# A change to a kernel

A Trainium2 kernel in Tile. Each change is traced through the code before it is run; then its result is given, and at the end why.

## The inputs

From the reference program:

~~~python
D_MODEL = 1024
BATCH = 1
SEQ = 1024
DEPTH = 1
PLE_DIM = 256
LRU_WIDTH = D_MODEL
LRU_BLOCKS = 8
LRU_BLOCK = LRU_WIDTH // LRU_BLOCKS
CONV_WIDTH = 4
LRU_C = 8.0
GLA_HEADS = 4
GLA_DK = D_MODEL // 2 // GLA_HEADS
GLA_DV = D_MODEL // GLA_HEADS
GLA_GATE_RANK = 16
GLA_TAU = 16.0
GLA_CHUNK = 64
PEER_HEADS = 8
PEER_KEYS = 128
PEER_EXPERTS = PEER_KEYS * PEER_KEYS
PEER_TOPK = 16
PEER_QDIM = 128
PEER_HALF = PEER_QDIM // 2
PEER_TOKEN_BLOCK = 128
DN_ALPHA = (2.0 * DEPTH) ** 0.25
DN_BETA = (8.0 * DEPTH) ** -0.25
LN_EPS = 1e-5
RMS_EPS = 1e-6
IN_SPLITS = (LRU_WIDTH, LRU_WIDTH, GLA_HEADS * GLA_DK, GLA_HEADS * GLA_DK,
             GLA_HEADS * GLA_DV, GLA_HEADS * GLA_DV, GLA_GATE_RANK, D_MODEL, D_MODEL)
IN_WIDTH = sum(IN_SPLITS)
kernel_name = "hawk_gla_peer_deepnorm_hybrid"
_first_inputs = setup_inputs
~~~

The reference program's inputs, by name, type and shape:

~~~text
x: float32 [1, 1024, 1024]
p: float32 [1, 1, 1024, 256]
w_in: float32 [1, 1024, 7184]
conv_w: float32 [1, 4, 1024]
conv_b: float32 [1, 1024]
lru_wr: float32 [1, 8, 128, 128]
lru_br: float32 [1, 8, 128]
lru_wi: float32 [1, 8, 128, 128]
lru_bi: float32 [1, 8, 128]
lru_lambda: float32 [1, 1024]
gla_wf2: float32 [1, 16, 512]
gla_bf: float32 [1, 512]
gla_norm_g: float32 [1, 1024]
w_out: float32 [1, 1024, 1024]
ln1_g: float32 [1, 1024]
ln1_b: float32 [1, 1024]
peer_wq: float32 [1, 1024, 1024]
peer_subkeys: float32 [1, 8, 2, 128, 64]
peer_u: float32 [1, 16384, 1024]
peer_v: float32 [1, 16384, 1024]
ple_gate_w: float32 [1, 1024, 1024]
ple_proj_w: float32 [1, 256, 1024]
ln2_g: float32 [1, 1024]
ln2_b: float32 [1, 1024]
~~~

## The kernel

This version passes the check below. Parts that the changes do not touch are left out, as marked.

~~~python
from contextlib import ExitStack
import concourse.bass as bass
import concourse.tile as tile
from concourse import mybir
from concourse.masks import make_identity
from concourse._compat import with_exitstack
F32 = mybir.dt.float32
F32R = mybir.dt.float32r
BF16 = mybir.dt.bfloat16
I32 = mybir.dt.int32
U32 = mybir.dt.uint32
AF = mybir.ActivationFunctionType
ALU = mybir.AluOpType
AX = mybir.AxisListType
PSUM = bass.MemoryType.PSUM
P = 128
T = 1024
D = 1024
KD = D // P
HT = 512
UT = 256
NH = T // HT
TT = HT // P
HEADS = 8
TOPK = 16
NSEL = HEADS * TOPK
KEYS = 128
ALPHA = 2.0 ** 0.25
LN_EPS = 1e-5
RMS_EPS = 1e-6
# ... lines 31 to 36 stand in the diff
    nc = tc.nc
# ... lines 38 to 59 stand in the diff
    make_identity(nc, ident)
    ones = mconst.tile([P, 1], F32, name="ones")
    nc.vector.memset(ones, 1.0)
    zeros_bf = mconst.tile([P, P], BF16, name="zeros_bf")
# ... lines 64 to 68 left out
    conv_w = load("conv_w", a["conv_w"], [P, 8, 4])
    conv_b = load("conv_b", a["conv_b"], [P, 8])
# ... lines 71 to 73 left out
    gla_bf = load("gla_bf", a["gla_bf"], [P, 4])
# ... lines 75 to 77 left out
    subk = load("subkeys", a["subkeys"], [P, HEADS, KEYS])
    nc.vector.tensor_scalar(gla_g, gla_g, 0.5, None, op0=ALU.mult)
    def row_bcast(t, src):
        nc.sync.dma_start(t, bass.AP(tensor=src.tensor, offset=src.offset, ap=[[0, P], [1, D]]))
# ... lines 82 to 88 stand in the diff
    j32i = mconst.tile([P, 1], I32, name="j32i")
    nc.vector.tensor_single_scalar(j32i, jcol, 31, op=ALU.bitwise_and)
    irow = mconst.tile([P, 32], I32, name="irow")
# ... lines 92 to 115 left out
    c4 = mconst.tile([P, 8], F32, name="c4")
# ... lines 117 to 120 left out
    nc.scalar.activation(e0, e0, AF.Exp, scale=-1.0)
# ... lines 122 to 126 left out
    for n in (15, 13, 11, 9, 7, 5, 3, 1):
        nc.vector.tensor_mul(e2, e2, e1)
        nc.vector.tensor_scalar(e2, e2, 1.0 / n, None, op0=ALU.add)
    nc.vector.scalar_tensor_tensor(e2, e2, 2.0, e0, op0=ALU.mult, op1=ALU.mult)
# ... lines 131 to 140 stand in the diff
    def mm3(o, wh, wl, xh, xl, first, last):
        nc.tensor.matmul(o, wh, xh, start=first, stop=False)
        nc.tensor.matmul(o, wh, xl, start=False, stop=False)
        nc.tensor.matmul(o, wl, xh, start=False, stop=last)
    def weights(src, name, shape):
        raw = wpool.tile(shape, F32, name=f"raw_{name}", tag="wraw")
        nc.sync.dma_start(raw, src)
        h = wpool.tile(shape, F32R, name=f"wh_{name}", tag="wh")
        l = wpool.tile(shape, F32R, name=f"wl_{name}", tag="wl")
        split(h, l, raw)
        return h, l
    def matT(src, X, name):
        wh, wl = weights(src, name, [P, KD, P])
# ... lines 154 to 160 stand in the diff
        kk = kd // n
        W = [weights(src[:, j * kk:(j + 1) * kk], name, [P, kk, 256]) for j in range(n)]
        for c in range(TT):
# ... lines 164 to 172 stand in the diff
    nc.vector.memset(h_last, 0.0)
    S = []
    for h in range(4):
        s_t = mconst.tile([P, 256], F32, name=f"S{h}")
        nc.vector.memset(s_t, 0.0)
        S.append(s_t)
    def lru_block(hf, n, X, m):
        zx = lru.tile([P, 3 + HT], F32, name="zx")
# ... lines 181 to 225 stand in the diff
        split(wh, wl, wfl)
        o = pz("pfl")
        for k in range(KD):
            mm3(o[:16], wh[:, k], wl[:, k], X[0][:, k], X[1][:, k], k == 0, k == KD - 1)
        fl = gla.tile([16, HT], F32, name="fl")
        nc.scalar.activation(fl, o[:16], AF.Copy)
        return fl
    def gla_head(hf, h, X, fl, m):
        o = pz("pf")
        nc.tensor.matmul(o, wf2[:, h * P:(h + 1) * P], fl, start=True, stop=True)
# ... lines 236 to 249 stand in the diff
        o = matT(a["w_z"][20 + h], X, "zk")
        k_ = gla.tile([P, HT], F32, name="k_")
        nc.scalar.activation(k_, o, AF.Copy)
# ... lines 253 to 266 stand in the diff
        pb = pz("pb")
        for c in range(TT):
            nc.tensor.matmul(pb[:, c * P:(c + 1) * P], rn[:, c:c + 1].to_broadcast([P, P]), ident, start=True, stop=True)
# ... lines 270 to 275 stand in the diff
            tr = gla.tile([P, HT], F32, name="tr")
            nc.scalar.activation(tr, o, AF.Tanh, scale=0.5)
            nc.vector.scalar_tensor_tensor(tr, tr, 1.0, o, op0=ALU.add, op1=ALU.mult)
            nc.vector.tensor_mul(oT[:, e], oT[:, e], tr)
            o = matT(a["w_z"][48 + n], X, "gb")
            tb = gla.tile([P, HT], F32, name="tb", tag="tr")
# ... lines 282 to 309 stand in the diff
            else:
                nc.vector.tensor_mul(Qv[:, :, 0, :], Qv[:, :, 0, :], Pv[:, :, 1, s - 1:s].to_broadcast([P, nb, s]))
            nc.vector.tensor_mul(Pv[:, :, 1, :], Pv[:, :, 1, :], Pv[:, :, 0, s - 1:s].to_broadcast([P, nb, s]))
# ... lines 313 to 323 stand in the diff
            nc.tensor.matmul(A[0:64, 64:128], ks[64][:, c, :], qs[64][:, c, :], start=False, stop=False,
                             skip_group_check=True)
            for b in range(2):
                nc.tensor.matmul(A[64 * b:64 * b + 32, 64 * b + 32:64 * b + 64], ks[32][:, 2 * c + b, :],
                                 qs[32][:, 2 * c + b, :], start=False, stop=b == 1, skip_group_check=True)
            for n, s in enumerate((16, 8, 4, 2, 1, 0)):
                kk = ks[s] if s else k_
                qq = qs[s] if s else q
                for b in range(4):
                    bs = slice(c * P + 32 * b, c * P + 32 * b + 32)
                    nc.tensor.matmul(B[32 * b:32 * b + 32, n, :], kk[:, bs], qq[:, bs], start=True, stop=True,
                                     skip_group_check=True)
            Bm = gla.tile([P, 6, 32], F32, name="Bm")
            nc.vector.tensor_mul(Bm, B, lmask)
            Dg = gla.tile([P, 32], F32, name="Dg")
            nc.vector.tensor_reduce(Dg, Bm.rearrange("p l i -> p i l"), axis=AX.X, op=ALU.add)
            AT = gla.tile([P, 4, 32], F32, name="AT", bufs=2)
# ... lines 341 to 363 stand in the diff
        return h, l
    def mixer(hf):
        X = act_split("x")
        for k in range(KD):
            raw = wpool.tile([P, HT], F32, name="xraw", tag="wraw")
            nc.sync.dma_start(raw, a["xT"][:, k, hf * HT:(hf + 1) * HT])
            split(X[0][:, k], X[1][:, k], raw)
# ... lines 371 to 379 stand in the diff
    def layer_norm(y, o, g, b, w):
        st = small.tile([P, 2, 6], F32, name=f"st{w}")
        for j in range(2):
# ... lines 383 to 385 left out
        rs = small.tile([P, 1], F32, name=f"rs{w}")
        nc.scalar.activation(rs, mv[:, 1:2], AF.Sqrt, bias=eps_l)
        nc.vector.reciprocal(rs, rs)
# ... lines 389 to 395 stand in the diff
            nc.vector.scalar_tensor_tensor(M[1][:, k], m[:, k], 0.5, M[0][:, k], op0=ALU.mult, op1=ALU.subtract)
        y = gla.tile([P, TT, D], F32, name="y", tag="m")
        for c in range(TT):
            t0 = hf * HT + c * P
            nc.sync.dma_start(y[:, c], a["x"][t0:t0 + P])
        for j in range(4):
# ... lines 402 to 408 stand in the diff
        for c in range(TT):
            layer_norm(y[:, c], y[:, c], ln1_g, ln1_b, 1)
            nc.sync.dma_start(x1_d[hf * TT + c], y[:, c])
            for k4 in range(2):
                o = pz("pt")
                for k in range(4):
                    kk = 4 * k4 + k
# ... lines 416 to 420 left out
        for h in range(HEADS):
# ... lines 422 to 424 left out
            sc = gla.tile([P, TT, 256], F32, name="sc_st", tag="v")
            o = [pz(f"psc{hp}") for hp in range(2)]
            for c in range(TT):
                ts = slice(c * P, (c + 1) * P)
                for hp in range(2):
                    pp = slice(64 * hp, 64 * hp + 64)
                    nc.tensor.matmul(o[hp][:, ts], qh[pp, ts], subk[pp, h], start=True, stop=True)
            for hp in range(2):
# ... lines 433 to 528 stand in the diff
        for s in range(NSEL):
            ug = gath.tile([P, D], F32, name="ug", tag="rows")
# ... lines 531 to 562 stand in the diff
        bt = gath.tile([P, D], F32, name="bt", tag="rows")
        nc.sync.dma_start(bt, base_d[ti])
        for e in range(2):
            es = slice(e * 512, (e + 1) * 512)
# ... lines 567 to 597 stand in the diff
                nc.sync.dma_start(raw, src)
                h = d_p.tile(shape, F32R, name=f"{name}h")
                l = d_p.tile(shape, F32R, name=f"{name}l")
                split(h, l, raw)
                return h, l
            def load_g(g):
                G = []
# ... lines 605 to 609 left out
            def hidden(g, i, G):
                o = hps.tile([P, HT], F32, name="ph", tag="h")
# ... lines 612 to 617 left out
                for q in range(2):
                    wq = w[:, 256 * q:256 * q + 256].rearrange("p (b t) -> p b t", t=16)
                    nc.vector.tensor_mul(wq, wq, G[q][:, :, i])
# ... lines 621 to 626 stand in the diff
                o = [vps.tile([P, 512], F32, name=f"pv{c}", tag="v") for c in range(TT)]
                for i in range(8):
                    r = (8 * g + i) * P
                    vh, vl = split_d(a["peer_v"][r:r + P, es], "v", [P, 512])
# ... lines 631 to 636 stand in the diff
                    else:
                        nc.vector.tensor_add(acc[c][:, es], acc[c][:, es], o[c])
            G = load_g(0)
            W = [hidden(0, i, G) for i in range(8)]
            for g in range(NG):
                value(g, W, 0)
                Wn = []
                if g + 1 < NG:
                    G = load_g(g + 1)
                    Wn += [hidden(g + 1, i, G) for i in range(RING - 8)]
                value(g, W, 1)
# ... lines 648 to 665 stand in the diff
    def cols(w, n):
        k = w.shape[0] // P
# ... lines 668 to 674 left out
    o["w_flow"] = c(w[:, 5120:5136].reshape(KD, P, 16).transpose(1, 0, 2))
    o["conv_w"] = c(g["conv_w"][0].reshape(4, 8, P).transpose(2, 1, 0))
    for n in ("conv_b", "lru_br", "lru_bi", "lru_lambda", "gla_norm_g"):
# ... lines 678 to 685 stand in the diff
    o["ple_proj_w"] = cols(g["ple_proj_w"][0], 4)
    o["peer_wq"] = cols(g["peer_wq"][0], 8)
# ... lines 688 to 711 left out
~~~

## The check

Each version is built for the chip and then run in the instruction-level simulator with its race detector on. The run must end, and the outputs must be finite and agree with the reference within bounds. A version can fail by a data race, a semaphore race, a deadlock, NaN or inf, wrong values, a read of memory that it has not written, or a refusal by the build. The simulator fills memory that was never written with NaN and refuses most reads of bytes that still belong to an earlier tile. Tile gives a tile its slot at its first write; tiles of one tag take their slots in the order in which the code first writes them, while other ready work may be reordered; a deadlock over slots is found when the kernel is built. The race detector takes semaphore waits and drains, with what follows from them, as order. Queue order serves between TensorE's matmuls and transposes, except in the row-tile case below; on another engine it does not order a compute instruction's write after an earlier compute instruction's read, whatever the distance. It also counts as data races, when nothing orders them, two engines on one PSUM bank and 32-partition quadrant, reads included; two matmuls from different row tiles of one tiling mode into one bank and quadrant; and two Pool instructions in which different Q7 cores both read or both write the same 16 partitions, the cores being counted from each operand's start partition. A wait on an engine's compute instruction covers its earlier compute instructions. Most reads of SBUF or PSUM bytes last written under another tensor's name are refused, padding included.

## Change 1, to the kernel above

~~~diff
--- before.py
+++ after.py
@@ -31,6 +31,11 @@
 NEG = -3.0e38
 ROWS = 6
 RING = 10
+RATE = (0.8, 0.4, 0.4, 1.0)
+GT = (0, 1, 6, 7)
+DT = (4, 5, 2, 3)
+DT_AT = ((2,), (3,), (), (), ())
+ORDER = "GABGAGAGBGAGBGBGG"
 LEVELS = (1, 2, 4, 8, 16, 32, 64)
 @with_exitstack
 def kernel_body(ctx: ExitStack, tc: tile.TileContext, a: dict, out: bass.AP, tap=None):
@@ -38,22 +43,25 @@
     const = ctx.enter_context(tc.tile_pool(name="const", bufs=1))
     acts = ctx.enter_context(tc.tile_pool(name="acts", bufs=1))
     peer = ctx.enter_context(tc.tile_pool(name="peer", bufs=1))
-    keep = ctx.enter_context(tc.tile_pool(name="keep", bufs=4))
+    keep = ctx.enter_context(tc.tile_pool(name="keep", bufs=3))
+    rt = ctx.enter_context(tc.tile_pool(name="rt", bufs=1))
     small = ctx.enter_context(tc.tile_pool(name="small", bufs=2))
     gath = ctx.enter_context(tc.tile_pool(name="gath", bufs=ROWS))
     ps_f = ctx.enter_context(tc.tile_pool(name="ps_f", bufs=1, space=PSUM))
     dram = ctx.enter_context(tc.tile_pool(name="dram", bufs=1, space=bass.MemoryType.DRAM))
     mctx = ctx.enter_context(ExitStack())
+    gla = mctx.enter_context(tc.tile_pool(name="gla", bufs=1))
+    wpool = mctx.enter_context(tc.tile_pool(name="wpool", bufs=2))
     mconst = mctx.enter_context(tc.tile_pool(name="mconst", bufs=1))
-    wpool = mctx.enter_context(tc.tile_pool(name="wpool", bufs=2))
-    lru = mctx.enter_context(tc.tile_pool(name="lru", bufs=1))
-    gla = mctx.enter_context(tc.tile_pool(name="gla", bufs=1))
-    rt = mctx.enter_context(tc.tile_pool(name="rt", bufs=1))
     ps = mctx.enter_context(tc.tile_pool(name="ps", bufs=1, space=PSUM))
+    lctx = mctx.enter_context(ExitStack())
+    lru = lctx.enter_context(tc.tile_pool(name="lru", bufs=2))
+    psg = lctx.enter_context(tc.tile_pool(name="psg", bufs=1, space=PSUM))
     x1_d = dram.tile([T // P, P, D], F32, name="x1_d")
     base_d = dram.tile([T // P, P, D], F32, name="base_d")
     g_d = dram.tile([KEYS // 8, P, HT // 16, 8, 16], F32, name="g_d")
     sc_d = dram.tile([T // P, P, HEADS, 2 * KEYS], F32, name="sc_d")
+    xs_d = dram.tile([2, P, KD, HT // 2], F32, name="xs_d")
     def pz(name):
         return ps.tile([P, 512], F32, name=name, tag="pz", bufs=3)
     ident = const.tile([P, P], F32, name="ident")
@@ -82,7 +90,7 @@
         return t
     iota128 = const.tile([P, P], F32, name="iota128")
     nc.gpsimd.iota(iota128, pattern=[[1, P]], base=0, channel_multiplier=0, allow_small_or_imprecise_dtypes=True)
-    iota16 = mconst.tile([P, TOPK], F32, name="iota16")
+    iota16 = const.tile([P, TOPK], F32, name="iota16")
     nc.gpsimd.iota(iota16, pattern=[[1, TOPK]], base=0, channel_multiplier=0, allow_small_or_imprecise_dtypes=True)
     jcol = mconst.tile([P, 1], I32, name="jcol")
     nc.gpsimd.iota(jcol, pattern=[[0, 1]], base=0, channel_multiplier=1)
@@ -131,10 +139,39 @@
     nc.vector.tensor_scalar(c4, lam, -1.0, 0.0, op0=ALU.mult, op1=ALU.max)
     nc.vector.tensor_add(c4, c4, e2)
     nc.vector.tensor_scalar(c4, c4, 4.0, None, op0=ALU.mult)
+    nz = mconst.tile([P, 8], F32, name="nz")
+    nc.vector.tensor_scalar(nz, c4, -2.0, None, op0=ALU.mult)
+    half = mconst.tile([P, 1], F32, name="half")
+    nc.vector.memset(half, 0.5)
+    minus1 = mconst.tile([P, 1], F32, name="minus1")
+    nc.vector.memset(minus1, -1.0)
+    ngla_bf = mconst.tile([P, 4], F32, name="ngla_bf")
+    nc.vector.tensor_scalar(ngla_bf, gla_bf, -1.0, None, op0=ALU.mult)
+    QS, KS = {}, {}
+    for lv in (1, 2, 4, 8, 16):
+        QS[lv] = mconst.tile([P, UT], F32, name=f"qs{lv}")
+        nc.gpsimd.memset(QS[lv], 0.0)
+        if lv > 1:
+            KS[lv] = mconst.tile([P, UT], F32, name=f"ks{lv}")
+            nc.gpsimd.memset(KS[lv], 0.0)
     eps_r = mconst.tile([P, 1], F32, name="eps_r")
     nc.vector.memset(eps_r, RMS_EPS)
     eps_l = const.tile([P, 1], F32, name="eps_l")
     nc.vector.memset(eps_l, LN_EPS)
+    flow = {"it": None, "credit": 0.0, "rate": 0.0, "routing": False, "scored": 0}
+    def pump(t):
+        if flow["it"] is None:
+            return
+        flow["credit"] += t * flow["rate"]
+        while flow["credit"] > 0:
+            x = next(flow["it"], None)
+            if x is None:
+                flow["it"] = None
+                return
+            if x < 0:
+                flow["credit"] = 0.0
+                return
+            flow["credit"] -= x
     def split(h, l, src):
         nc.scalar.activation(h, src, AF.Copy)
         nc.vector.tensor_tensor(l, src, h, op=ALU.subtract)
@@ -154,7 +191,10 @@
         o = pz(f"p{name}")
         for k in range(KD):
             mm3(o, wh[:, k], wl[:, k], X[0][:, k], X[1][:, k], k == 0, k == KD - 1)
+        pump(5.2)
         return o
+    def rows(X):
+        return [[x[:, k] for k in range(KD)] for x in X]
     def mat(src, X, name, kd, done):
         o = [pz(f"p{name}{c}").rearrange("p (c e) -> p c e", c=2) for c in range(TT // 2)]
         n = max(kd // 4, 1)
@@ -164,9 +204,10 @@
             ts = slice(c * P, (c + 1) * P)
             for k in range(kd):
                 wh, wl = W[k // kk]
-                mm3(o[c // 2][:, c % 2], X[0][:, k, ts], X[1][:, k, ts], wh[:, k % kk], wl[:, k % kk],
+                mm3(o[c // 2][:, c % 2], X[0][k][:, ts], X[1][k][:, ts], wh[:, k % kk], wl[:, k % kk],
                     k == 0, k == kd - 1)
             done(c, o[c // 2][:, c % 2])
+            pump(0.33 * kd)
     conv_tail = mconst.tile([P, 8, 3], F32, name="conv_tail")
     nc.vector.memset(conv_tail, 0.0)
     h_last = mconst.tile([P, 8], F32, name="h_last")
@@ -181,45 +222,50 @@
         nc.vector.tensor_copy(zx[:, :3], conv_tail[:, n])
         o = matT(a["w_z"][n], X, "zx")
         nc.scalar.activation(zx[:, 3:], o, AF.Copy)
+        ua = lru.tile([P, HT], F32, name="ua")
+        nc.scalar.activation(ua, o, AF.Identity, bias=conv_b[:, n:n + 1], scale=conv_w[:, n, 3:4])
         if hf + 1 < NH:
             nc.vector.tensor_copy(conv_tail[:, n], zx[:, HT:HT + 3])
-        wr = lru.tile([P, P], F32, name="wr", bufs=2)
-        wi = lru.tile([P, P], F32, name="wi", bufs=2)
-        nc.sync.dma_start(wr, a["lru_wr"][n])
-        nc.sync.dma_start(wi, a["lru_wi"][n])
-        ua = lru.tile([P, HT], F32, name="ua")
-        nc.vector.tensor_scalar(ua, zx[:, 3:], conv_w[:, n, 3:4], conv_b[:, n:n + 1], op0=ALU.mult, op1=ALU.add)
+        wri = lru.tile([P, 2, P], F32, name="wri")
+        nc.sync.dma_start(wri, a["lru_wri"][n])
         for j in (2, 1, 0):
             nc.vector.scalar_tensor_tensor(ua, zx[:, j:j + HT], conv_w[:, n, j:j + 1], ua, op0=ALU.mult, op1=ALU.add)
+        yield
         pr = pz("pr")
-        nc.tensor.matmul(pr, wr, ua, start=True, stop=True)
+        nc.tensor.matmul(pr, wri[:, 0], ua, start=True, stop=True)
         pi = pz("pi")
-        nc.tensor.matmul(pi, wi, ua, start=True, stop=True)
+        nc.tensor.matmul(pi, wri[:, 1], ua, start=True, stop=True)
+        pump(1.7)
         r = lru.tile([P, HT], F32, name="r")
         nc.scalar.activation(r, pr, AF.Sigmoid, bias=lru_br[:, n:n + 1])
         iu = lru.tile([P, HT], F32, name="iu")
         nc.scalar.activation(iu, pi, AF.Sigmoid, bias=lru_bi[:, n:n + 1])
         nc.vector.tensor_mul(iu, iu, ua)
+        c0 = lru.tile([P, HT], F32, name="c0", tag="gy")
+        nc.scalar.activation(c0, r, AF.Exp, scale=nz[:, n:n + 1])
         nc.scalar.activation(r, r, AF.Tanh, scale=c4[:, n:n + 1])
+        nc.scalar.activation(c0, c0, AF.Identity, bias=half, scale=0.5)
         c = lru.tile([P, HT], F32, name="c")
-        nc.vector.tensor_scalar(c, r, 1.0, None, op0=ALU.add)
-        nc.vector.reciprocal(c, c)
+        nc.vector.scalar_tensor_tensor(c, r, 1.0, c0, op0=ALU.add, op1=ALU.mult)
+        nc.vector.scalar_tensor_tensor(c, c, 2.0, c0, op0=ALU.subtract, op1=ALU.mult)
         nc.scalar.activation(r, r, AF.Sqrt)
-        nc.vector.scalar_tensor_tensor(iu, iu, 2.0, c, op0=ALU.mult, op1=ALU.mult)
+        nc.vector.scalar_tensor_tensor(iu, iu, -2.0, c, op0=ALU.mult, op1=ALU.mult)
         nc.vector.tensor_mul(iu, iu, r)
-        nc.vector.tensor_scalar(c, c, 2.0, -1.0, op0=ALU.mult, op1=ALU.add)
-        h = lru.tile([P, HT], F32, name="h")
-        nc.vector.tensor_tensor_scan(h, c, iu, h_last[:, n:n + 1], op0=ALU.mult, op1=ALU.add)
+        nc.scalar.activation(c, c, AF.Identity, bias=minus1, scale=-2.0)
+        nc.vector.tensor_tensor_scan(iu, c, iu, h_last[:, n:n + 1], op0=ALU.mult, op1=ALU.add)
         if hf + 1 < NH:
-            nc.vector.tensor_copy(h_last[:, n:n + 1], h[:, HT - 1:HT])
+            nc.vector.tensor_copy(h_last[:, n:n + 1], iu[:, HT - 1:HT])
+        yield
         o = matT(a["w_z"][8 + n], X, "zy")
         gy = lru.tile([P, HT], F32, name="gy")
         nc.scalar.activation(gy, o, AF.Gelu)
-        nc.vector.tensor_mul(h, h, gy)
+        nc.vector.tensor_mul(iu, iu, gy)
+        yield
         o = matT(a["w_z"][40 + n], X, "ga")
         tg = lru.tile([P, HT], F32, name="tg", tag="gy")
         nc.scalar.activation(tg, o, AF.Tanh, scale=0.5)
-        nc.vector.scalar_tensor_tensor(m[:, n], tg, 1.0, h, op0=ALU.add, op1=ALU.mult)
+        nc.vector.scalar_tensor_tensor(m[:, n], tg, 1.0, iu, op0=ALU.add, op1=ALU.mult)
+        yield
     def gla_flow(X):
         wh = gla.tile([P, KD, 16], F32R, name="wfh")
         wl = gla.tile([P, KD, 16], F32R, name="wfl_")
@@ -236,14 +282,17 @@
         al = gla.tile([P, HT], F32, name="al")
         ab = gla.tile([P, HT], F32, name="ab")
         nc.scalar.activation(ab, o, AF.Abs, bias=gla_bf[:, h:h + 1])
-        nc.vector.tensor_scalar(al, o, gla_bf[:, h:h + 1], 0.0, op0=ALU.add, op1=ALU.min)
+        nc.scalar.activation(al, o, AF.Relu, bias=ngla_bf[:, h:h + 1], scale=-1.0)
         nc.scalar.activation(ab, ab, AF.Exp, scale=-1.0)
         nc.scalar.activation(ab, ab, AF.Ln, bias=1.0)
-        nc.vector.tensor_sub(al, al, ab)
-        nc.scalar.activation(al, al, AF.Tanh, scale=1.0 / 32.0)
-        nc.vector.tensor_scalar(al, al, -1.0, 1.0, op0=ALU.mult, op1=ALU.add)
-        nc.vector.reciprocal(al, al)
-        nc.vector.tensor_scalar(al, al, 2.0, -1.0, op0=ALU.mult, op1=ALU.add)
+        nc.vector.tensor_add(al, al, ab)
+        c0 = gla.tile([P, HT], F32, name="c0", tag="tr")
+        nc.scalar.activation(c0, al, AF.Exp, scale=-1.0 / 16.0)
+        nc.scalar.activation(al, al, AF.Tanh, scale=-1.0 / 32.0)
+        nc.scalar.activation(c0, c0, AF.Identity, bias=half, scale=0.5)
+        nc.vector.scalar_tensor_tensor(al, al, 1.0, c0, op0=ALU.subtract, op1=ALU.mult)
+        nc.vector.scalar_tensor_tensor(al, al, 2.0, c0, op0=ALU.add, op1=ALU.mult)
+        nc.scalar.activation(al, al, AF.Identity, bias=minus1, scale=2.0)
         o = matT(a["w_z"][16 + h], X, "zq")
         q_ = gla.tile([P, HT], F32, name="q_")
         nc.scalar.activation(q_, o, AF.Copy, scale=128.0 ** -0.5)
@@ -253,14 +302,21 @@
         v = gla.tile([P, TT, 256], F32, name="v")
         def v_done(c, o):
             nc.scalar.activation(v[:, c], o, AF.Copy)
-        mat(a["w_v"][h], X, "zv", KD, v_done)
+        mat(a["w_v"][h], rows(X), "zv", KD, v_done)
+        yield
         oT = gla.tile([P, 2, HT], F32, name="oT")
-        pn = pz("pn")
         for u in range(HT // UT):
-            gla_unit(hf, h, u, al[:, u * UT:(u + 1) * UT], q_[:, u * UT:(u + 1) * UT], k_[:, u * UT:(u + 1) * UT],
-                     v[:, u * UT // P:(u + 1) * UT // P], oT[:, :, u * UT:(u + 1) * UT], pn)
+            yield from gla_unit(hf, h, u, al[:, u * UT:(u + 1) * UT], q_[:, u * UT:(u + 1) * UT],
+                                k_[:, u * UT:(u + 1) * UT], v[:, u * UT // P:(u + 1) * UT // P],
+                                oT[:, :, u * UT:(u + 1) * UT])
         if tap and hf == 0:
             tap(f"oT{h}", oT)
+        sq = gla.tile([P, 2, HT], F32, name="sq", tag="v")
+        nc.scalar.activation(sq, oT, AF.Square)
+        pn = pz("pn")
+        for g in range(TT):
+            for e in range(2):
+                nc.tensor.matmul(pn[:, g:g + 1], sq[:, e, g * P:(g + 1) * P], ones, start=e == 0, stop=e == 1)
         rn = gla.tile([P, TT], F32, name="rn")
         nc.scalar.activation(rn, pn[:, :TT], AF.Sqrt, bias=eps_r, scale=1.0 / 256.0)
         nc.vector.reciprocal(rn, rn)
@@ -270,6 +326,7 @@
         for e in range(2):
             n = 2 * h + e
             nc.vector.scalar_tensor_tensor(oT[:, e], oT[:, e], gla_g[:, n:n + 1], pb, op0=ALU.mult, op1=ALU.mult)
+        yield
         for e in range(2):
             n = 2 * h + e
             o = matT(a["w_z"][32 + n], X, "gr")
@@ -282,28 +339,27 @@
             nc.scalar.activation(tb, o, AF.Tanh, scale=0.5)
             nc.vector.scalar_tensor_tensor(oT[:, e], tb, 1.0, oT[:, e], op0=ALU.add, op1=ALU.mult)
             nc.vector.tensor_add(m[:, n], m[:, n], oT[:, e])
-    def gla_unit(hf, h, u, Pd, q, k_, v, oT, pn):
+        yield
+    def gla_unit(hf, h, u, Pd, q, k_, v, oT):
         qs, ks = {}, {}
         Qd = gla.tile([P, UT], F32, name="Qd")
         for s in LEVELS:
             nb = UT // (2 * s)
             Pv = Pd.rearrange("p (n two s) -> p n two s", two=2, s=s)
             Qv = Qd.rearrange("p (n two s) -> p n two s", two=2, s=s)
+            qv = q.rearrange("p (n two s) -> p n two s", two=2, s=s)
+            kv = k_.rearrange("p (n two s) -> p n two s", two=2, s=s)
             if s <= 16:
-                qs[s] = gla.tile([P, UT], F32, name=f"qs{s}")
-                nc.vector.tensor_mul(qs[s], q, Pd)
-                if s == 1:
-                    ks[s] = k_
-                else:
-                    ks[s] = gla.tile([P, UT], F32, name=f"ks{s}")
-                    nc.vector.tensor_mul(ks[s], k_, Qd)
+                qs[s] = QS[s]
+                ks[s] = KS[s] if s > 1 else k_
+                qo = qs[s].rearrange("p (n two s) -> p n two s", two=2, s=s)[:, :, 1, :]
+                ko = ks[s].rearrange("p (n two s) -> p n two s", two=2, s=s)[:, :, 0, :]
             else:
-                qs[s] = gla.tile([P, nb, s], F32, name=f"qs{s}")
-                ks[s] = gla.tile([P, nb, s], F32, name=f"ks{s}")
-                qv = q.rearrange("p (n two s) -> p n two s", two=2, s=s)
-                kv = k_.rearrange("p (n two s) -> p n two s", two=2, s=s)
-                nc.vector.tensor_mul(qs[s], qv[:, :, 1, :], Pv[:, :, 1, :])
-                nc.vector.tensor_mul(ks[s], kv[:, :, 0, :], Qv[:, :, 0, :])
+                qo = qs[s] = gla.tile([P, nb, s], F32, name=f"qs{s}")
+                ko = ks[s] = gla.tile([P, nb, s], F32, name=f"ks{s}")
+            nc.vector.tensor_mul(qo, qv[:, :, 1, :], Pv[:, :, 1, :])
+            if s > 1:
+                nc.vector.tensor_mul(ko, kv[:, :, 0, :], Qv[:, :, 0, :])
             if s == 1:
                 nc.vector.tensor_copy(Qv[:, :, 0, :], Pv[:, :, 1, :])
                 nc.vector.memset(Qv[:, :, 1, :], 1.0)
@@ -313,11 +369,11 @@
         qP = gla.tile([P, UT], F32, name="qP")
         nc.vector.tensor_mul(qP, q, Pd)
         nc.vector.tensor_mul(Qd, k_, Qd)
-        sq = gla.tile([P, 2, UT], F32, name="sq", tag="ab")
+        yield
         for c in range(UT // P):
             cs = slice(c * P, (c + 1) * P)
             g = u * (UT // P) + c
-            pA = ps.tile([P, 320], F32, name="pA", tag="pA")
+            pA = psg.tile([P, 320], F32, name="pA")
             A = pA[:, :P]
             B = pA[:, P:].rearrange("p (l i) -> p l i", i=32)
             nc.tensor.matmul(A, zeros_bf, zeros_bf, start=True, stop=False, skip_group_check=True)
@@ -341,23 +397,22 @@
             nc.vector.tensor_tensor(AT, Dg[:, None, :].to_broadcast([P, 4, 32]),
                                     bmask[:, :, None].to_broadcast([P, 4, 32]), op=ALU.mult)
             nc.vector.tensor_add(AT, AT, A.rearrange("p (b i) -> p b i", b=4))
-            po = ps.tile([P, 2, P], F32, name="po", tag="po")
+            po = psg.tile([P, 2, P], F32, name="po")
             for e in range(2):
                 es = slice(e * P, (e + 1) * P)
                 nc.tensor.matmul(po[:, e], S[h][:, es], qP[:, cs], start=True, stop=False)
                 nc.tensor.matmul(po[:, e], v[:, c, es], AT, start=False, stop=True)
             nc.scalar.activation(oT[:, :, cs], po, AF.Copy)
-            nc.scalar.activation(sq[:, :, cs], po, AF.Square)
-            for e in range(2):
-                nc.tensor.matmul(pn[:, g:g + 1], sq[:, e, cs], ones, start=e == 0, stop=e == 1, skip_group_check=True)
             if hf + 1 < NH or g + 1 < TT:
-                pk = ps.tile([P, 384], F32, name="pk", tag="pk")
+                pk = psg.tile([P, 384], F32, name="pk")
                 nc.tensor.transpose(pk[:, :P], Qd[:, cs], ident)
                 kT = gla.tile([P, P], F32, name="kT", bufs=2)
                 nc.scalar.activation(kT, pk[:, :P], AF.Copy)
                 nc.tensor.matmul(pk[:, P:], kT, v[:, c, :], start=True, stop=True)
                 nc.vector.scalar_tensor_tensor(S[h], S[h], Pd[:, (c + 1) * P - 1:(c + 1) * P], pk[:, P:],
                                                op0=ALU.mult, op1=ALU.add)
+            pump(2.5)
+            yield
     def act_split(name):
         h = acts.tile([P, KD, HT], F32R, name=f"{name}h", tag="acth")
         l = acts.tile([P, KD, HT], F32R, name=f"{name}l", tag="actl")
@@ -371,9 +426,13 @@
         m = gla.tile([P, KD, HT], F32, name="m")
         fl = gla_flow(X)
         for h in range(4):
-            lru_block(hf, 2 * h, X, m)
-            lru_block(hf, 2 * h + 1, X, m)
-            gla_head(hf, h, X, fl, m)
+            A = lru_block(hf, 2 * h, X, m)
+            B = lru_block(hf, 2 * h + 1, X, m)
+            G = gla_head(hf, h, X, fl, m)
+            for x in ORDER:
+                next({"A": A, "B": B, "G": G}[x])
+            for x in (A, B, G):
+                assert next(x, None) is None
         if tap:
             tap(f"m{hf}", m)
         return m
@@ -389,7 +448,7 @@
         nc.vector.tensor_scalar(o, y, mv[:, 0:1], rs, op0=ALU.subtract, op1=ALU.mult)
         nc.vector.tensor_mul(o, o, g)
         nc.vector.tensor_add(o, o, b)
-    def post(hf, m):
+    def post(hf, m, scored, block):
         M = act_split("m")
         for k in range(KD):
             nc.scalar.activation(M[0][:, k], m[:, k], AF.Copy, scale=0.5)
@@ -402,7 +461,7 @@
             js = slice(j * 256, (j + 1) * 256)
             def mix_done(c, o):
                 nc.vector.scalar_tensor_tensor(y[:, c, js], y[:, c, js], ALPHA, o, op0=ALU.mult, op1=ALU.add)
-            mat(a["w_out"][j], M, "mix", KD, mix_done)
+            mat(a["w_out"][j], rows(M), "mix", KD, mix_done)
         X = act_split("x1")
         ln1_g = row_bcast(gla.tile([P, D], F32, name="ln1_g", tag="v"), a["ln1_g"])
         ln1_b = row_bcast(gla.tile([P, D], F32, name="ln1_b", tag="oT"), a["ln1_b"])
@@ -433,96 +492,132 @@
                 nc.scalar.activation(sc[:, :, hp * KEYS:(hp + 1) * KEYS], o[hp].rearrange("p (c k) -> p c k", c=TT), AF.Copy)
             for c in range(TT):
                 nc.sync.dma_start(sc_d[hf * TT + c, :, h], sc[:, c])
+            if h == HEADS - 1:
+                flow["scored"] = hf + 1
+            scored(h)
         E = []
         for k in range(2):
             raw = wpool.tile([P, HT], F32, name="eraw", tag="wraw")
             nc.sync.dma_start(raw, a["pT"][:, k, hf * HT:(hf + 1) * HT])
             E.append(raw)
-        Eh = lru.tile([P, 2, HT], F32R, name="Eh", tag="h")
-        El = lru.tile([P, 2, HT], F32R, name="El", tag="c")
+        Eh = [gla.tile([P, HT], F32R, name=f"Eh{k}", tag=t) for k, t in ((0, "al"), (1, "ab"))]
+        El = [gla.tile([P, HT], F32R, name=f"El{k}", tag=t) for k, t in ((0, "q_"), (1, "k_"))]
         for k in range(2):
-            split(Eh[:, k], El[:, k], E[k])
+            split(Eh[k], El[k], E[k])
         for j in range(4):
             js = slice(j * 256, (j + 1) * 256)
+            block(j)
             tg = gla.tile([P, TT, 256], F32, name="tge", tag="oT")
             def gate_done(c, o):
                 nc.scalar.activation(tg[:, c], o, AF.Tanh, scale=0.5)
-            mat(a["ple_gate_w"][j], X, "plg", KD, gate_done)
+            mat(a["ple_gate_w"][j], rows(X), "plg", KD, gate_done)
             def proj_done(c, o):
                 nc.vector.scalar_tensor_tensor(tg[:, c], tg[:, c], 1.0, o, op0=ALU.add, op1=ALU.mult)
                 nc.vector.scalar_tensor_tensor(tg[:, c], y[:, c, js], 2.0 * ALPHA, tg[:, c], op0=ALU.mult, op1=ALU.add)
                 nc.sync.dma_start(base_d[hf * TT + c, :, js], tg[:, c])
             mat(a["ple_proj_w"][j], (Eh, El), "plp", 2, proj_done)
         return X
+    def drain(it):
+        for _ in it:
+            pass
     HG = 4
-    def route(ti, dense):
-        gate = keep.tile([P, NSEL], F32, name="gate")
-        keys = rt.tile([P, 2, NSEL], F32, name="keys")
+    def route(ti, dense, R):
+        while flow["scored"] <= ti // TT:
+            yield -1.0
+        flow["routing"] = True
+        if dense:
+            K3 = acts.tile([P, 3, P], F32, name="K3", bufs=TT)
+            gate = K3[:, 2]
+        else:
+            gate = keep.tile([P, NSEL], F32, name="gate")
+        v16 = rt.tile([P, 2 * HEADS, TOPK], F32, name="v16")
+        i16 = rt.tile([P, 2 * HEADS, TOPK], U32, name="i16")
         for g in range(HEADS // HG):
             sc = rt.tile([P, 2 * HG, KEYS], F32, name="sc")
             nc.sync.dma_start(sc, sc_d[ti, :, g * HG:(g + 1) * HG].rearrange("p h (two k) -> p (h two) k", two=2))
-            v16 = rt.tile([P, 2 * HG, TOPK], F32, name="v16")
-            i16 = rt.tile([P, 2 * HG, TOPK], U32, name="i16")
-            for n in range(2 * HG):
-                nc.vector.max(v16[:, n, 0:8], sc[:, n])
-                nc.vector.max_index(i16[:, n, 0:8], v16[:, n, 0:8], sc[:, n])
-                nc.vector.match_replace(sc[:, n], v16[:, n, 0:8], sc[:, n], NEG)
-                nc.vector.max(v16[:, n, 8:16], sc[:, n])
-                nc.vector.max_index(i16[:, n, 8:16], v16[:, n, 8:16], sc[:, n])
-            i16f = rt.tile([P, 2 * HG, TOPK], F32, name="i16f")
-            nc.vector.tensor_copy(i16f, i16)
-            v2 = v16.rearrange("p (h two) k -> p h two k", two=2)
-            i2 = i16f.rearrange("p (h two) k -> p h two k", two=2)
-            cand = rt.tile([P, HG, TOPK, TOPK], F32, name="cand", tag="sc")
-            bs = rt.tile([P, HG, TOPK], F32, name="bs")
-            bp = rt.tile([P, HG, TOPK], U32, name="bp")
-            B4 = [P, HG, TOPK, TOPK]
-            nc.vector.tensor_tensor(cand, v2[:, :, 0, :, None].to_broadcast(B4),
-                                    v2[:, :, 1, None, :].to_broadcast(B4), op=ALU.add)
-            for h in range(HG):
-                cf = cand[:, h].rearrange("p i j -> p (i j)")
-                nc.vector.max(bs[:, h, 0:8], cf)
-                nc.vector.max_index(bp[:, h, 0:8], bs[:, h, 0:8], cf)
-                nc.vector.match_replace(cf, bs[:, h, 0:8], cf, NEG)
-                nc.vector.max(bs[:, h, 8:16], cf)
-                nc.vector.max_index(bp[:, h, 8:16], bs[:, h, 8:16], cf)
-            rk = rt.tile([P, 2, HG, TOPK], U32, name="rk")
-            nc.vector.tensor_single_scalar(rk[:, 0], bp, 4, op=ALU.logical_shift_right)
-            nc.vector.tensor_single_scalar(rk[:, 1], bp, 15, op=ALU.bitwise_and)
-            gs = slice(g * HG * TOPK, (g + 1) * HG * TOPK)
-            rkf = rt.tile([P, 2, HG, TOPK], F32, name="rkf")
-            nc.vector.tensor_copy(rkf, rk)
+            for m in range(2 * HG):
+                n = 2 * HG * g + m
+                nc.vector.max(v16[:, n, 0:8], sc[:, m])
+                nc.vector.max_index(i16[:, n, 0:8], v16[:, n, 0:8], sc[:, m])
+                nc.vector.match_replace(sc[:, m], v16[:, n, 0:8], sc[:, m], NEG)
+                nc.vector.max(v16[:, n, 8:16], sc[:, m])
+                nc.vector.max_index(i16[:, n, 8:16], v16[:, n, 8:16], sc[:, m])
+                yield 1.0
+        i16f = rt.tile([P, 2 * HEADS, TOPK], F32, name="i16f")
+        nc.vector.tensor_copy(i16f, i16)
+        v2 = v16.rearrange("p (h two) k -> p h two k", two=2)
+        i2 = i16f.rearrange("p (h two) k -> p h two k", two=2)
+        cand = rt.tile([P, HEADS, 80], F32, name="cand", tag="sc")
+        nc.vector.tensor_tensor(cand[:, :, 0:16], v2[:, :, 1, :], v2[:, :, 0, 0:1].to_broadcast([P, HEADS, 16]), op=ALU.add)
+        nc.vector.tensor_tensor(cand[:, :, 16:72].rearrange("p h (i j) -> p h i j", j=8),
+                                v2[:, :, 0, 1:8, None].to_broadcast([P, HEADS, 7, 8]),
+                                v2[:, :, 1, None, 0:8].to_broadcast([P, HEADS, 7, 8]), op=ALU.add)
+        nc.vector.tensor_tensor(cand[:, :, 72:80], v2[:, :, 0, 8:16], v2[:, :, 1, 0:1].to_broadcast([P, HEADS, 8]), op=ALU.add)
+        yield 1.0
+        bs = rt.tile([P, HEADS, TOPK], F32, name="bs")
+        bp = rt.tile([P, HEADS, TOPK], U32, name="bp")
+        for h in range(HEADS):
+            cf = cand[:, h]
+            nc.vector.max(bs[:, h, 0:8], cf)
+            nc.vector.max_index(bp[:, h, 0:8], bs[:, h, 0:8], cf)
+            nc.vector.match_replace(cf, bs[:, h, 0:8], cf, NEG)
+            nc.vector.max(bs[:, h, 8:16], cf)
+            nc.vector.max_index(bp[:, h, 8:16], bs[:, h, 8:16], cf)
+            yield 0.7
+        rk = rt.tile([P, 2, NSEL], U32, name="rk")
+        bpf = bp.rearrange("p h k -> p (h k)")
+        nc.vector.tensor_single_scalar(rk[:, 0], bpf, 3, op=ALU.logical_shift_right)
+        nc.vector.tensor_single_scalar(rk[:, 1], bpf, 7, op=ALU.bitwise_and)
+        rkf = rt.tile([P, 2, NSEL], F32, name="rkf")
+        nc.vector.tensor_copy(rkf, rk)
+        w = rt.tile([P, NSEL], F32, name="w", tag="w2")
+        e8 = rt.tile([P, NSEL], F32, name="e8")
+        nc.vector.tensor_copy(w, bpf)
+        nc.vector.tensor_scalar(w, w, -72.0, 0.0, op0=ALU.add, op1=ALU.max)
+        nc.vector.tensor_scalar(e8, rkf[:, 0], 1.0, 8.0, op0=ALU.is_equal, op1=ALU.mult)
+        nc.vector.tensor_add(rkf[:, 1], rkf[:, 1], e8)
+        nc.vector.tensor_sub(rkf[:, 1], rkf[:, 1], w)
+        nc.vector.tensor_scalar(rkf[:, 0], rkf[:, 0], -1.0, 0.0, op0=ALU.add, op1=ALU.max)
+        nc.vector.tensor_add(rkf[:, 0], rkf[:, 0], w)
+        yield 1.5
+        keys = K3[:, :2] if dense else rt.tile([P, 2, NSEL], F32, name="keys", tag="rk")
+        B4 = [P, HG, TOPK, TOPK]
+        for g in range(HEADS // HG):
+            hs = slice(g * HG, (g + 1) * HG)
             for p in range(2):
-                nc.vector.tensor_tensor(cand, rkf[:, p, :, :, None].to_broadcast(B4),
+                rv = rkf[:, p].rearrange("p (h k) -> p h k", k=TOPK)[:, hs]
+                eq = rt.tile(B4, F32, name="eq", tag="sc")
+                nc.vector.tensor_tensor(eq, rv[:, :, :, None].to_broadcast(B4),
                                         iota16[:, None, None, :].to_broadcast(B4), op=ALU.is_equal)
-                nc.vector.tensor_tensor(cand, cand, i2[:, :, p, None, :].to_broadcast(B4), op=ALU.mult)
-                nc.vector.tensor_reduce(keys[:, p, gs].rearrange("p (h k) -> p h k", h=HG), cand, axis=AX.X, op=ALU.add)
-            gv = gate[:, gs].rearrange("p (h k) -> p h k", h=HG)
-            nc.vector.tensor_tensor(gv, bs, bs[:, :, 0:1].to_broadcast([P, HG, TOPK]), op=ALU.subtract)
-            nc.scalar.activation(gv, gv, AF.Exp)
-            sm = rt.tile([P, HG], F32, name="sm")
-            nc.vector.tensor_reduce(sm, gv, axis=AX.X, op=ALU.add)
-            nc.vector.reciprocal(sm, sm)
-            nc.vector.tensor_tensor(gv, gv, sm[:, :, None].to_broadcast([P, HG, TOPK]), op=ALU.mult)
-        o = pz("pidx")
+                nc.vector.tensor_tensor(eq, eq, i2[:, hs, p, None, :].to_broadcast(B4), op=ALU.mult)
+                nc.vector.tensor_reduce(keys[:, p].rearrange("p (h k) -> p h k", k=TOPK)[:, hs], eq, axis=AX.X, op=ALU.add)
+                yield 3.4
+        gv = gate.rearrange("p (h k) -> p h k", h=HEADS)
+        nc.vector.tensor_tensor(gv, bs, bs[:, :, 0:1].to_broadcast([P, HEADS, TOPK]), op=ALU.subtract)
+        nc.scalar.activation(gv, gv, AF.Exp)
+        sm = rt.tile([P, HEADS], F32, name="sm")
+        nc.vector.tensor_reduce(sm, gv, axis=AX.X, op=ALU.add)
+        nc.vector.reciprocal(sm, sm)
+        nc.vector.tensor_tensor(gv, gv, sm[:, :, None].to_broadcast([P, HEADS, TOPK]), op=ALU.mult)
         if dense:
-            T3 = acts.tile([P, 3, P], F32, name="T3", bufs=TT)
-            for n, x in enumerate((keys[:, 0], keys[:, 1], gate)):
-                nc.tensor.transpose(o[:, n * P:(n + 1) * P], x, ident)
-            nc.scalar.activation(T3, o[:, :3 * P].rearrange("p (n t) -> p n t", n=3), AF.Copy)
-            return T3
-        idf = rt.tile([P, NSEL], F32, name="idf")
+            R[ti] = K3
+            flow["routing"] = False
+            return
+        idf = rt.tile([P, NSEL], F32, name="idf", tag="e8")
         nc.vector.scalar_tensor_tensor(idf, keys[:, 0], float(KEYS), keys[:, 1], op0=ALU.mult, op1=ALU.add)
         idx = keep.tile([P, NSEL], I32, name="idx")
         nc.vector.tensor_copy(idx, idf)
+        o = ps_f.tile([P, D], F32, name="pidx", tag="ffn")
         nc.tensor.transpose(o[:, :P], idf, ident)
         idxT = keep.tile([P, P], I32, name="idxT")
         nc.vector.tensor_copy(idxT, o[:, :P])
         if tap:
             tap(f"idx{ti}", idx)
             tap(f"gate{ti}", gate)
-        return idx, idxT, gate
-    def gather_tile(ti, idx, idxT, gate):
+        R[ti] = (idx, idxT, gate)
+        flow["routing"] = False
+        yield 1.0
+    def gather_u(ti, idx, idxT, gate, H):
         x1 = peer.tile([P, D], F32, name="x1g")
         nc.sync.dma_start(x1, x1_d[ti])
         hid = small.tile([P, NSEL], F32, name="hid")
@@ -531,32 +626,65 @@
             nc.gpsimd.indirect_dma_start(out=ug, out_offset=None, in_=a["peer_u"],
                                          in_offset=bass.IndirectOffsetOnAxis(ap=idx[:, s:s + 1], axis=0))
             nc.vector.scalar_tensor_tensor(ug, ug, 1.0, x1, op0=ALU.mult, op1=ALU.mult, accum_out=hid[:, s:s + 1])
+            yield 1.46
         if tap:
             tap(f"hid{ti}", hid)
         nc.scalar.activation(hid, hid, AF.Gelu)
         nc.vector.tensor_mul(hid, hid, gate)
+        H.append(hid)
+    def gather_v(ti, idx, idxT, gate, H):
         ffn = ps_f.tile([P, D], F32, name="ffn")
-        nc.tensor.transpose(ffn[:, :P], hid, ident)
+        nc.tensor.transpose(ffn[:, :P], H[0], ident)
         pw = small.tile([P, P], F32, name="pw")
         nc.scalar.activation(pw, ffn[:, :P], AF.Copy)
-        R = 8
-        for ph in range(32 // R):
-            w32 = peer.tile([P, 4, R, 32], F32, name="w32")
-            nc.gpsimd.memset(w32, 0.0)
+        N = 4
+        for ph in range(32 // N):
+            w32 = peer.tile([P, 4, N, 32], F32, name="w32", bufs=2)
+            nc.vector.memset(w32, 0.0)
             for c in range(4):
-                dst = w32[:, c].rearrange("p r e -> p (r e)")[:, ph * R:ph * R + (R - 1) * 33 + 1:33]
-                nc.vector.tensor_copy(dst, pw[:, 32 * c + ph * R:32 * c + ph * R + R])
-            for r in range(R):
+                dst = w32[:, c].rearrange("p r e -> p (r e)")[:, ph * N:ph * N + (N - 1) * 33 + 1:33]
+                nc.vector.tensor_copy(dst, pw[:, 32 * c + ph * N:32 * c + ph * N + N])
+            for r in range(N):
                 for c in range(4):
-                    t = 32 * c + ph * R + r
+                    t = 32 * c + ph * N + r
                     vg = gath.tile([P, D], F32, name="vg", tag="rows")
                     nc.gpsimd.indirect_dma_start(out=vg, out_offset=None, in_=a["peer_v"],
                                                  in_offset=bass.IndirectOffsetOnAxis(ap=idxT[:, t:t + 1], axis=0))
                     for e in range(2):
                         nc.tensor.matmul(ffn[32 * c:32 * c + 32, e * 512:(e + 1) * 512], w32[:, c, r],
                                          vg[:, e * 512:(e + 1) * 512], start=ph == 0 and r == 0,
-                                         stop=ph == 32 // R - 1 and r == R - 1, skip_group_check=True)
+                                         stop=ph == 32 // N - 1 and r == N - 1, skip_group_check=True)
+                    yield 1.46
         finish(ti, ffn)
+    def weave(*its):
+        its = list(its)
+        while its:
+            stuck = True
+            for it in list(its):
+                x = next(it, None)
+                if x is None:
+                    its.remove(it)
+                elif x >= 0:
+                    yield x
+                if x is None or x >= 0:
+                    stuck = False
+            if stuck:
+                yield -1.0
+    def chain(*its):
+        for it in its:
+            yield from it
+    def gathers():
+        H = {t: [] for t in GT}
+        yield from route(GT[0], False, R)
+        for c in range(len(GT) + 1):
+            its, rs = [], [route(t, True, R) for t in DT_AT[c]]
+            if c < len(GT):
+                its.append(gather_u(GT[c], *R[GT[c]], H[GT[c]]))
+            if c + 1 < len(GT):
+                rs.append(route(GT[c + 1], False, R))
+            if c > 0:
+                its.append(gather_v(GT[c - 1], *R[GT[c - 1]], H[GT[c - 1]]))
+            yield from weave(*its, chain(*rs))
     def finish(ti, ffn):
         ln2_g = row_bcast(gath.tile([P, D], F32, name="ln2_g", tag="rows"), a["ln2_g"])
         ln2_b = row_bcast(gath.tile([P, D], F32, name="ln2_b", tag="rows"), a["ln2_b"])
@@ -567,31 +695,43 @@
             nc.vector.scalar_tensor_tensor(bt[:, es], bt[:, es], 0.5, ffn[:, es], op0=ALU.mult, op1=ALU.add)
         layer_norm(bt, bt, ln2_g, ln2_b, 2)
         nc.sync.dma_start(out[ti * P:(ti + 1) * P], bt)
-    def dense_gates(R, g_p, hps):
-        for tb in range(HT // 16):
-            T3 = R[tb * 16 // P]
-            gs = g_p.tile([P, KEYS, 16], F32, name="gst", tag="g")
+    def dense_gates(n, g_b, gps):
+        K3 = R[DT[n]]
+        o = gps.tile([P, 512], F32, name="pk3", tag="g")
+        for j in range(3):
+            nc.tensor.transpose(o[:, j * P:(j + 1) * P], K3[:, j], ident)
+        T3 = g_b.tile([P, 3, P], F32, name="T3")
+        nc.scalar.activation(T3, o[:, :3 * P].rearrange("p (n t) -> p n t", n=3), AF.Copy)
+        N3 = g_b.tile([P, 3, P], F32, name="N3")
+        nc.scalar.activation(N3, o[:, :3 * P].rearrange("p (n t) -> p n t", n=3), AF.Copy, scale=-1.0)
+        for tb in range(P // 16):
+            gs = g_b.tile([P, KEYS, 16], F32, name="gst", tag="g")
             for q in range(4):
-                o = hps.tile([P, 4, KEYS], F32, name="pg", tag="h")
+                o = gps.tile([P, 4, KEYS], F32, name="pg", tag="g")
                 for r in range(4):
-                    t = (tb * 16 + q * 4 + r) % P
-                    oj = g_p.tile([P, P], F32, name="oj", bufs=4)
-                    nc.vector.tensor_scalar(oj, iota128, T3[:, 1, t:t + 1], None, op0=ALU.is_equal)
-                    oi = g_p.tile([P, P], F32, name="oi", bufs=4)
-                    nc.vector.tensor_scalar(oi, iota128, T3[:, 0, t:t + 1], T3[:, 2, t:t + 1], op0=ALU.is_equal,
-                                            op1=ALU.mult)
+                    t = tb * 16 + q * 4 + r
+                    tt = slice(t, t + 1)
+                    oj = g_b.tile([P, P], F32, name="oj", bufs=4)
+                    nc.vector.tensor_scalar(oj, iota128, T3[:, 1, tt], None, op0=ALU.is_equal)
+                    oi = g_b.tile([P, P], F32, name="oi", bufs=4)
+                    if r % 2:
+                        nc.vector.tensor_scalar(oi, iota128, T3[:, 0, tt], T3[:, 2, tt], op0=ALU.is_equal, op1=ALU.mult)
+                    else:
+                        nc.scalar.activation(oi, iota128, AF.Abs, bias=N3[:, 0, tt])
+                        nc.scalar.activation(oi, oi, AF.Relu, bias=T3[:, 2, tt], scale=N3[:, 2, tt])
                     nc.tensor.matmul(o[:, r], oj, oi, start=True, stop=True)
                 nc.scalar.activation(gs[:, :, 4 * q:4 * q + 4].rearrange("p i t -> p t i"), o, AF.Copy)
-            nc.sync.dma_start(g_d[:, :, tb].rearrange("g j i t -> j g (i t)"),
+                pump(0.9)
+            nc.sync.dma_start(g_d[:, :, n * P // 16 + tb].rearrange("g j i t -> j g (i t)"),
                               gs.rearrange("p (g i) t -> p g (i t)", i=8))
-    def dense(X, R):
+            yield
+    def dense(X):
         with ExitStack() as dctx:
             g_p = dctx.enter_context(tc.tile_pool(name="g_p", bufs=2))
             d_p = dctx.enter_context(tc.tile_pool(name="d_p", bufs=3))
             hps = dctx.enter_context(tc.tile_pool(name="hps", bufs=2, space=PSUM))
             vps = dctx.enter_context(tc.tile_pool(name="vps", bufs=4, space=PSUM))
             acc = [d_p.tile([P, D], F32, name=f"acc{c}", bufs=1) for c in range(TT)]
-            dense_gates(R, g_p, hps)
             NG = KEYS // 8
             def split_d(src, name, shape):
                 raw = d_p.tile(shape, F32, name=f"{name}r")
@@ -621,6 +761,7 @@
                 wh = d_p.tile([P, HT], F32R, name="wdh", bufs=RING)
                 wl = d_p.tile([P, HT], F32R, name="wdl", bufs=RING)
                 split(wh, wl, w)
+                pump(5.2)
                 return wh, wl
             def value(g, W, e):
                 es = slice(e * 512, (e + 1) * 512)
@@ -631,6 +772,7 @@
                     for c in range(TT):
                         ts = slice(c * P, (c + 1) * P)
                         mm3(o[c], W[i][0][:, ts], W[i][1][:, ts], vh, vl, i == 0, i == 7)
+                    pump(2.6)
                 for c in range(TT):
                     if g == 0:
                         nc.vector.tensor_copy(acc[c][:, es], o[c])
@@ -648,18 +790,48 @@
                 if g + 1 < NG:
                     Wn += [hidden(g + 1, i, G) for i in range(RING - 8, 8)]
                 W = Wn
+            if flow["it"] is not None:
+                drain(flow["it"])
             for c in range(TT):
-                finish(TT + c, acc[c])
-    m = mixer(0)
-    post(0, m)
-    R = [route(c, False) for c in range(TT)]
-    for c in range(TT):
-        gather_tile(c, *R[c])
+                finish(DT[c], acc[c])
+    R = {}
+    def start(h):
+        if h == HEADS - 1:
+            flow["it"] = gathers()
+            flow["rate"] = RATE[0]
+    def nothing(j):
+        pass
+    X = post(0, mixer(0), start, nothing)
+    for n in range(2):
+        nc.sync.dma_start(xs_d[n], X[n][:, :, HT // 2:].bitcast(F32))
+    flow["rate"] = RATE[1]
     m = mixer(1)
-    X = post(1, m)
-    R = [route(TT + c, True) for c in range(TT)]
+    flow["rate"] = RATE[2]
+    lctx.close()
+    with ExitStack() as gctx:
+        g_b = gctx.enter_context(tc.tile_pool(name="g_b", bufs=2))
+        gps = gctx.enter_context(tc.tile_pool(name="gps", bufs=2, space=PSUM))
+        def after(n):
+            while DT[n] not in R:
+                next(flow["it"])
+            return dense_gates(n, g_b, gps)
+        first = chain(after(2), after(3))
+        def scored(h):
+            next(first)
+            next(first)
+        def block(j):
+            if j < 2:
+                while flow["routing"]:
+                    next(flow["it"])
+                drain(route(DT[j], True, R))
+            else:
+                drain(dense_gates(j - 2, g_b, gps))
+        X = post(1, m, scored, block)
     mctx.close()
-    dense(X, R)
+    for n in range(2):
+        nc.sync.dma_start(X[n][:, :, HT // 2:].bitcast(F32), xs_d[n])
+    flow["rate"] = RATE[3]
+    dense(X)
 def layouts(np, i):
     def c(x):
         return np.ascontiguousarray(x)
@@ -678,8 +850,7 @@
         o[n] = c(g[n][0].reshape(8, P).T)
     o["gla_bf"] = c(g["gla_bf"][0].reshape(4, P).T)
     o["gla_wf2"] = c(g["gla_wf2"][0])
-    o["lru_wr"] = c(g["lru_wr"][0])
-    o["lru_wi"] = c(g["lru_wi"][0])
+    o["lru_wri"] = c(np.stack([g["lru_wr"][0], g["lru_wi"][0]], axis=2))
     o["w_v"] = cols(w[:, 3072:4096], 4)
     o["w_out"] = cols(g["w_out"][0], 4)
     o["ple_gate_w"] = cols(g["ple_gate_w"][0], 4)
~~~

### Trace

1. Hunks in order.
- Constants: RATE, GT, DT, DT_AT, ORDER.
- Pools: `keep` 4→3, `rt` outlives `mctx`, `gla`/`wpool` precede `mconst`; new `lctx` holds `lru` (bufs=2) and `psg`; DRAM `xs_d`.
- `iota16` moves to `const`.
- nz/half/minus1/ngla_bf, persistent QS/KS, `pump`.
- `matT`/`mat` pump; `rows`.
- `lru_block` becomes a generator with a Newton reciprocal, in-place scan and `wri`.
- `gla_head`: new gate, `sq` in tag "v". `gla_unit`: half-filled QS/KS, `psg` tiles.
- `mixer` interleaves by ORDER. `post` takes callbacks; Eh/El use gla tags.
- `route`: 80 candidates, K3 or keep tiles, `pidx` in tag "ffn".
- `gather_u`/`gather_v`, `weave`, `gathers`.
- `dense_gates` uses `g_b`, `gps`; half its rows come from ScalarE.
- Dense and driver: tiles 4,5,2,3 dense, 0,1,6,7 gathered. Layout `lru_wri`.

2. PSUM banks. Mixer: pz 3, pA/po/pk 3, ffn 2 (1024 fp32 is 4 KiB): 8. After `lctx.close()`: 3+2+gps 2=7. Dense: hps 2+vps 4+2=8. `lru` and `psg` opened last, so the pool stack pops in order. Closed.

3. SBUF in the mixer, bytes, from printed tiles: const 1120, acts 38912, peer 8192, keep 4608, rt 11296, small 2560, gath 24576, gla 44960, wpool 24576, mconst about 21472, lru 2×13344=26688. The sum is 208960 against about 212992 (208 KiB). About 4 KB remains for tiles in left-out mask and lambda lines, so it fits on what is printed. In post(1), `g_b` takes 16384+4096+6144=26624, under the 26688 freed. Dense gains rt 11296 and 64 of `iota16`, and loses 1536 of keep and 4096 of oj/oi; its u tiles are left out, so that total cannot be formed.

4. ORDER: 17 letters, G 9, A 4, B 4. `lru_block` has 4 yields. `gla_head`: 1 after `mat`, 2×(1+2)=6 from units, 1 after the norm, 1 last: 9. The asserts therefore hold. Is `m[:, n]` read before it is written? A's last yield is letter 11 and B's letter 15; `tensor_add(m[:, n], ...)` runs in letter 17. Closed.

5. LRU arithmetic. With t=tanh(c4·r), c0=(exp(-2·c4·r)+1)/2=1/(1+t). Then c=(1+t)c0, and (c-2)c0=-1/(1+t). `iu*-2*c` is positive 2iu/(1+t), and `-2c-1` is 2/(1+t)-1, the old decay. The Exp reads r before the in-place Tanh. The scan writes `iu` at the index it reads, in one ascending pass, so the output trails the read. The later `h` uses all became `iu`. `wri`: stacking on axis 2 gives [8,P,2,P], and `wri[:, 0]` is wr.

6. GLA gate. Relu(-o-bf) is -min(x,0); adding ln(1+e^-|x|) gives L=-logsigmoid. c0=(e^(-L/16)+1)/2, t=tanh(-L/32), 1/(1-t)=c0. (t-1)c0, then (·+2)c0, is the Newton step; 2c-1 is the decay. `c0` and `tr` share a slot in sequence. `sq` in tag "v" is written after the last unit's read of v. `pn` groups run one after another, so a later start clears only the bits of finished columns.

7. QS/KS. The GpSimd memset writes all 256 columns; later only q's half 1 and k's half 0 are rewritten, so the other halves stay 0. Level s pairs a second-half query with a first-half key, and those entries keep their old products. The lmask lines are left out. Reuse across heads is a tracked write after read.

8. Routing decode. A pair in the top 16 needs (i+1)(j+1)≤16: row 0 with 16 columns, rows 1–7 with 8, rows 8–15 with column 0 cover it. p=5: rk (0,5) gives (0,5). p=12: (1,4), e8=8, gives (0,12). p=16: (2,0) gives (1,0). p=71: (8,7) gives (7,7). p=75: (9,3), w=3, gives i=8+3=11, j=0. All right. `keys` in tag "rk" is first written after the copy into `rkf`; `eq` follows `cand`; `idf` follows `e8`.

9. Is there a slot cycle on tag "ffn", bufs=1? In weave c=1, gather_v(0) holds ffn while route(6) may emit `pidx`. That transpose waits for ffn(0)'s release, which needs the remaining vg gathers and finish(0). None of these needs idxT(6) or anything of route(6): gather_u(1) uses idx(1), and rows slots go only between ug, vg and finish tiles. ffn(1) comes in weave 2, after `pidx`, which needs post(1)'s scores; post(1) uses no rows slot. If block(0) drains route(4) meanwhile, its "e8" waits for `pidx(6)`, and gather_v(0) does not need route(4). No cycle.

10. keep, bufs=3: live tiles are c-1, c, c+1; route(7) in weave 2 is the fourth and reuses tile 0, last read in weave 1. K3, bufs=4: routes 2,3,4,5. `hid`, bufs=2: two live. `x1g`: sequential.

11. Generators. `scored` calls next twice for 8 heads, 16; two `dense_gates` give 8 yields each, 16. `after(3)` needs route(3), in weave 1 before route(6), so it needs only scored=1. route(6) yields -1 until `flow["scored"]` is 2, and `weave` skips it unless all are stuck. `block` finishes a route in progress before draining its own, so rt tiles are not interleaved.

12. Is `base_d[ti]` read before it is written? post(0) after h=7 pumps about 53×0.8=42, roughly route(0) alone; finish(0) follows 128 gathers at 1.46. finish(6) needs route(6), 128 u gathers and 128 v gathers, about 400 credit after scoring, while post(1) has under 60 left. It lands in dense. Closed.

13. Dense columns. g_d block n covers DT[n]; columns 0–255 of X are tiles 4,5, and columns 256–511 are reloaded from `xs_d`, written by post(0) with tiles 2,3. `finish(DT[c], acc[c])` matches. Both DMAs bitcast to F32, so there is no cast; the Trainium skill says a float32r destination otherwise casts, which only the GpSimd path can do. The bytes are already rounded values. Could the build object to a float32r matmul operand last written by a DMA as F32? The Trainium skill does not say, and no printed line refuses it.

14. ScalarE one-hot: |iota-key| is 0 at the match, giving Relu(gate)=gate; at distance d≥1, gate-gate·d≤0 gives 0. Gates are positive. Row parity only picks the engine. The w32 diagonal with N=4: the last start is 28, +99=127, inside 128.

15. After `mctx.close()` the pumped code uses ident, iota16, eps_l, rt, keep, small, peer, gath and ps_f, all still open. No read through a closed pool.

16. No step reached a fault. The riskiest new access is `pidx` in the single "ffn" slot during gather_v, closed by gather_v(0) and finish(0) needing nothing of route(6). Left over are the F32 reload of a float32r tile and the narrow SBUF room. The forecast is a pass.

Verdict before the run: it passes the check (chance of passing: 80 in 100).

### Result

The version passed the check.

## Why change 1 passed

A near version produced NaN or inf:

~~~text
NonfiniteError: sc_d_102 has 131072 nan elements, 100%
~~~

From that version to this one:

~~~diff
--- before.py
+++ after.py
@@ -32,5 +32,5 @@
 ROWS = 6
 RING = 10
-RATE = (0.8, 0.8, 0.8, 0.65)
+RATE = (0.8, 0.4, 0.4, 1.0)
 GT = (0, 1, 6, 7)
 DT = (4, 5, 2, 3)
@@ -159,5 +159,5 @@
     eps_l = const.tile([P, 1], F32, name="eps_l")
     nc.vector.memset(eps_l, LN_EPS)
-    flow = {"it": None, "credit": 0.0, "rate": 0.0, "routing": False}
+    flow = {"it": None, "credit": 0.0, "rate": 0.0, "routing": False, "scored": 0}
     def pump(t):
         if flow["it"] is None:
@@ -165,9 +165,12 @@
         flow["credit"] += t * flow["rate"]
         while flow["credit"] > 0:
-            try:
-                flow["credit"] -= next(flow["it"])
-            except StopIteration:
+            x = next(flow["it"], None)
+            if x is None:
                 flow["it"] = None
                 return
+            if x < 0:
+                flow["credit"] = 0.0
+                return
+            flow["credit"] -= x
     def split(h, l, src):
         nc.scalar.activation(h, src, AF.Copy)
@@ -490,4 +493,6 @@
             for c in range(TT):
                 nc.sync.dma_start(sc_d[hf * TT + c, :, h], sc[:, c])
+            if h == HEADS - 1:
+                flow["scored"] = hf + 1
             scored(h)
         E = []
@@ -518,4 +523,6 @@
     HG = 4
     def route(ti, dense, R):
+        while flow["scored"] <= ti // TT:
+            yield -1.0
         flow["routing"] = True
         if dense:
@@ -653,10 +660,15 @@
         its = list(its)
         while its:
+            stuck = True
             for it in list(its):
                 x = next(it, None)
                 if x is None:
                     its.remove(it)
-                else:
+                elif x >= 0:
                     yield x
+                if x is None or x >= 0:
+                    stuck = False
+            if stuck:
+                yield -1.0
     def chain(*its):
         for it in its:
@@ -666,10 +678,9 @@
         yield from route(GT[0], False, R)
         for c in range(len(GT) + 1):
-            its, rs = [], []
+            its, rs = [], [route(t, True, R) for t in DT_AT[c]]
             if c < len(GT):
                 its.append(gather_u(GT[c], *R[GT[c]], H[GT[c]]))
             if c + 1 < len(GT):
                 rs.append(route(GT[c + 1], False, R))
-            rs += [route(t, True, R) for t in DT_AT[c]]
             if c > 0:
                 its.append(gather_v(GT[c - 1], *R[GT[c - 1]], H[GT[c - 1]]))
~~~

The version could most easily have broken at `nc.sync.dma_start(sc, sc_d[ti, :, g * HG:(g + 1) * HG]...)` in `route` for tile 6. Its scores are written only in `post(1, ...)`, while `gathers` is started in `post(0, ...)`. The rule comes from the check's text: never-written memory holds NaN.

`while flow["scored"] <= ti // TT: yield -1.0` decides it. `scored` becomes 2 only once the store for `h == HEADS - 1` of half 1 has been emitted, so Tile sees the store before the load.

The near version lacks that guard, and its message gives 131072 NaN elements. That is one such load, 128 × 4 × 256; likely tile 6, which the message does not name. Recounted at rate 0.8, about 318 credit is available by the end of `mixer(1)`, and route(0) plus the first weave cost about 302. So route(6) starts too early.

The lower rate alone would not protect (not run): `after(3)` forces route(3) before `post(1, ...)`, and in the near version's order `chain` runs route(6) ahead of it. In the new order without the guard, `chain` would step straight into route(6) after it.

Putting the `DT_AT` routes first matters too. With route(6) ahead, `while DT[n] not in R` would spin for ever on -1 (not run). The `x < 0` test in `pump` and `stuck` in `weave` let the emission continue without it.

On a chip. No chip run of this version is shown, and a pass in the simulator leaves that open.

The trace in hindsight. The forecast was right. Step 11 decided it: route(6) yields -1 until `scored` is 2, and route(3) precedes it. It did not spell out the NaN read, and step 16 ranked `pidx` as riskier.

Step 12 is false in "finish(0) follows 128 gathers": it follows 128 u gathers and 128 v gathers of tile 0, 256 in all. Its conclusion stands.

The pass settles for the build and the simulator the float32r reload doubted in step 13 and the space that step 3 could not total for the dense phase. Steps 3 and 7 rested partly on left-out lines, the `mconst` total and `lmask`.

To carry over. When a generator is pumped from another phase's code, check that each DRAM read is emitted after its store by an explicit state test rather than by pacing, and that code which forces the generator cannot spin on that test.
